# A change to a kernel

A Trainium2 kernel in raw Bass. Each change is traced through the code before it is run; then its result is given, and at the end why.

## The inputs

From the reference program:

~~~python
D_MODEL = 1024
BATCH = 1
SEQ = 512
DEPTH = 2
CHUNK = 128
D_SGU = D_MODEL
SGU_GROUPS = 8
SGU_GC = D_SGU // SGU_GROUPS
D_POOL = D_MODEL
POOL_WINDOWS = (2, 4, 8, 16)
POOL_GROUPS = len(POOL_WINDOWS)
POOL_GC = D_POOL // POOL_GROUPS
D_CONV = D_MODEL
CONV_WIDTH = 31
N_BRANCH = 3
D_FF = -(-8 * D_MODEL // (3 * 256)) * 256
EPS = 1e-6
OFF_U = 0
OFF_V = OFF_U + D_SGU
OFF_POOL = OFF_V + D_SGU
OFF_GLU = OFF_POOL + D_POOL
OFF_GATE = OFF_GLU + 2 * D_CONV
D_IN = OFF_GATE + N_BRANCH * D_MODEL
kernel_name = "hybrid_sgu_pool_conv_adaln_block"
_drawn_inputs = setup_inputs
def setup_inputs(seed: int = 0) -> dict:
    key = jax.random.key(seed)
    ks = jax.random.split(key, 32)
    L, D = DEPTH, D_MODEL
    def nrm(k, shape, scale):
        return jax.random.normal(k, shape, dtype=jnp.float32) * scale
    return {
        "x": nrm(ks[0], (BATCH, SEQ, D), 1.0),
        "c": nrm(ks[1], (BATCH, D), 1.0),
        "w_ada": nrm(ks[2], (L, D, 6 * D), 0.5 * D ** -0.5),
        "b_ada": nrm(ks[3], (L, 6 * D), 0.01),
        "g_mix": 1.0 + nrm(ks[4], (L, D), 0.1),
        "w_in": nrm(ks[5], (L, D, D_IN), D ** -0.5),
        "b_in": nrm(ks[6], (L, D_IN), 0.01),
        "sgu_ln_g": 1.0 + nrm(ks[7], (L, D_SGU), 0.1),
        "sgu_ln_b": nrm(ks[8], (L, D_SGU), 0.01),
        "sgu_w_s": nrm(ks[9], (L, SGU_GROUPS, CHUNK, CHUNK), 0.5 * CHUNK ** -0.5),
        "sgu_b_s": 1.0 + nrm(ks[10], (L, SGU_GROUPS, CHUNK), 0.1),
        "w_pa": nrm(ks[11], (L, D_SGU, D), D_SGU ** -0.5),
        "pool_w": nrm(ks[12], (L, POOL_GROUPS, POOL_GC, POOL_GC), POOL_GC ** -0.5),
        "pool_scale": 1.0 + nrm(ks[13], (L, D_POOL), 0.1),
        "w_pb": nrm(ks[14], (L, D_POOL, D), D_POOL ** -0.5),
        "conv_w": nrm(ks[15], (L, CONV_WIDTH, D_CONV), CONV_WIDTH ** -0.5),
        "conv_b": nrm(ks[16], (L, D_CONV), 0.01),
        "conv_ln_g": 1.0 + nrm(ks[17], (L, D_CONV), 0.1),
        "conv_ln_b": nrm(ks[18], (L, D_CONV), 0.01),
        "w_pc": nrm(ks[19], (L, D_CONV, D), D_CONV ** -0.5),
        "w_out": nrm(ks[20], (L, D, D), D ** -0.5),
        "g_ffn": 1.0 + nrm(ks[21], (L, D), 0.1),
        "w_ffn_in": nrm(ks[22], (L, D, 2 * D_FF), D ** -0.5),
        "w_ffn_out": nrm(ks[23], (L, D_FF, D), D_FF ** -0.5),
        "g_final": 1.0 + nrm(ks[24], (D,), 0.1),
    }
def setup_inputs(seed=0):
    import zlib
    import numpy as np
    out = dict(_drawn_inputs(seed))
    spreads = {}
    factors = {'b_ada': 3.554,
     'b_in': 8.0,
     'sgu_ln_g': 8.0,
     'sgu_ln_b': 64.0,
     'sgu_b_s': 3.361,
     'conv_b': 8.0,
     'conv_ln_g': 3.247,
     'conv_ln_b': 42.214,
     'pool_scale': 3.109}
    for name, (base, spread) in spreads.items():
        noise = np.random.default_rng([zlib.crc32(name.encode()), seed]).standard_normal(out[name].shape)
        drawn = base * np.exp(spread * noise) if base else spread * noise
        out[name] = __import__('jax').numpy.asarray(drawn.astype(out[name].dtype))
    for name, factor in factors.items():
        out[name] = (out[name] * factor).astype(out[name].dtype)
    return out
~~~

## The kernel

This version passes the check below. Parts that the changes do not touch are left out, as marked.

~~~python
import concourse.bass as bass
from concourse import mybir
import numpy as np
from contextlib import ExitStack
P = 128
D = 1024
S = 512
HS = S // 2
DEPTH = 2
CT = D // P
D_FF = 2816
FT = D_FF // P
TAPS = 31
PAD = TAPS - 1
WINDOWS = (2, 4, 8, 16)
WMAX = max(WINDOWS)
EPS = 1e-6
UC = 1024
UNIT, at = {}, 0
for stage, n in (("V", 8), ("A", 16), ("U", 8), ("BRA", 16), ("P", 8), ("POOL", 2), ("BRB", 16),
                 ("BRC", 16), ("OUT", 8), ("FI", 2 * FT), ("FO", FT)):
    UNIT[stage] = at
    at += n
UNITS = at
RING = 4
RAW = 2
def bases(*counts):
    out, n = {}, 0
    for name, k in counts:
        out[name] = n
        n += k
    return out, n
ACT_EVAC, N_ACT_EVAC = bases(("A", 8), ("U", 8), ("BRA", 8), ("P", 8), ("BRB", 8), ("BRC", 8), ("FI", FT))
DVE_EVAC, N_DVE_EVAC = bases(("V", 8), ("A", 8), ("U", 8), ("BRA", 8), ("BRB", 8), ("BRC", 8), ("OUT", 12), ("FO", 16))
SPLIT, N_SPLIT = bases(("N1", 16), ("U", 8), ("P", 8), ("POOL", 8), ("C", 8), ("BRC", 8), ("N2", 16), ("FI", FT))
SQ, N_SQ = bases(("C", 8), ("OUT", 12), ("FO", 16))
FO_B = (6, 0, 1, 2, 3, 4, 5, 7)
ADA_HALVES = 12
PRO_DVE = 5
ADA_CHUNKS = 4 * ADA_HALVES
A_TAPS = (0, 12, 20, 28, 36, 44, 57, 70, 74)
U_TAPS = A_TAPS[-1]
BRA_TAPS = (114, 127, 140, 153, 166, 179, 192, 205, 210)
P_TAPS = (210, 212, 214, 216, 218, 219, 220, 221, 222)
BRB_TAPS = (222, 229, 236, 242, 8 * TAPS)
DVE_STEPS = 382
COL, N_COL = bases(("g_mix", 8), ("b_in", 64), ("g_ffn", 8), ("conv_b", 8), ("conv_g", 8), ("conv_lb", 8),
                   ("pool_scale", 8), ("conv_w", 8 * TAPS))
FIX, N_FIX = bases(("b_ada", 48 * DEPTH + 16), ("g_final", 8), ("c", 8), ("eps", 1), ("head", 4 * WMAX),
                   ("ident", P), ("ones", P), ("mean", P))
BT = {"u": 0, "v": 8, "p": 16, "a": 24, "ag": 32, "gate": 40}
GT_M, SH_F, SC_F, GT_F, SH_M, SC_M = (8 * j for j in range(6))
class Sem:
    def __init__(self, handle, per_layer=0, start=0, unit=1):
        self.h, self.per, self.start, self.unit = handle, per_layer, start, unit
    def at(self, layer, n):
        assert not isinstance(n, int) or n + self.start > 0
        return (layer * self.per + (n + self.start)) * self.unit
class Steps:
    def __init__(self, eng, sem):
        self.eng, self.sem, self.layer, self.n, self.loop = eng, sem, 0, 0, None
    def did(self, ins):
        ins.then_inc(self.sem.h, 1)
        self.n += 1
    def settle(self):
        n = self.n if self.loop is None else self.loop + self.n
        self.eng.wait_ge(self.sem.h, self.sem.at(self.layer, n))
def trunk(nc, xT, fixed, cols, rows, ws, w_ada, weights, out):
    f32, f32r = mybir.dt.float32, mybir.dt.float32r
    ALU, ACT = mybir.AluOpType, mybir.ActivationFunctionType
    AX = mybir.AxisListType
    ds = bass.ds
    top = [1152]
    def aligned(n):
        return -(-n // 32) * 32
    def place(name, width, dt=f32, offset=None):
        if offset is None:
            offset = top[0]
            top[0] += aligned(4 * width)
        return nc.alloc_sbuf_tensor_at(name, [P, width], dt, offset=offset), offset
# ... lines 81 to 91 left out
    atmp, _ = place("atmp", 2 * S)
    dtmp, _ = place("dtmp", 2 * S)
    sq, _ = place("sq", 2 * S)
    ssum, _ = place("ssum", S)
    rstd, _ = place("rstd", S)
    col, _ = place("col", N_COL)
    fix, _ = place("fix", N_FIX)
# ... lines 99 to 104 left out
    FREE = FT - 2 * CT
    OPA, OPB = (FREE, 0), (FREE + CT, CT)
    gap = lo_at + 4 * 2 * CT * S
    assert gap + 4 * 2 * FREE * S == hi_at + 4 * FREE * S
    ZW = PAD + S
# ... lines 110 to 115 left out
    PW = WMAX - 1 + S
# ... lines 117 to 122 left out
    psum = nc.alloc_psum_tensor("psum", [P, 8 * 512], f32)
    def bank(b):
        return psum[:, 512 * b:512 * b + 512]
    def tile(t, k, w=S):
        return t[:, k * w:(k + 1) * w]
    def half(t, k, f, w=S):
        return t[:, k * w + f * HS:k * w + (f + 1) * HS]
    def half3(t, k0, k1, f):
        return t[:, :].rearrange("p (k t) -> p k t", k=CT)[:, k0:k1, f * HS:(f + 1) * HS]
    def c1(t, k):
        return t[:, k:k + 1]
    ident = fix[:, FIX["ident"]:FIX["ident"] + P]
    ones = fix[:, FIX["ones"]:FIX["ones"] + P]
    mean = fix[:, FIX["mean"]:FIX["mean"] + P]
    eps = c1(fix, FIX["eps"])
    ctx = ExitStack()
    with ctx:
        def sem(name, per_layer=0, start=0, unit=1):
            return Sem(ctx.enter_context(nc.semaphore(name)), per_layer, start, unit)
# ... lines 142 to 152 left out
        std_ready = sem("std_ready", 6, 2)
# ... lines 154 to 160 left out
        stat_ready = sem("stat_ready", 6, 2)
# ... lines 162 to 166 left out
        x_lo = sem("x_lo", N_SPLIT)
        sq_added = sem("sq_added", N_SQ, 8 + 2)
        zsum_ready = sem("zsum_ready", 1)
        centered = sem("centered", 8)
        vstat_ready = sem("vstat_ready", 4)
        v_ready = sem("v_ready", 4)
        added = sem("added", 8)
        ada_used = sem("ada_used", ADA_CHUNKS, 2)
        ada_read = sem("ada_read", ADA_HALVES, 4)
        pro_acc_ready = sem("pro_acc_ready")
        dve_step = sem("dve_step", DVE_STEPS)
        last_std = sem("last_std")
        y_ready = sem("y_ready")
        block = ctx.enter_context(nc.Block())
        @block.sync
        def _(sp):
            sp.dma_start(fix[:, :], fixed[:, :]).then_inc(fix_in.h, 16)
            for h in range(3):
                if h == 2:
                    sp.dma_start(x[:, :], xT[:, :]).then_inc(x_in.h, 16)
                sp.dma_start(pro_raw[h][:, :].rearrange("p (c n) -> p c n", c=4),
                             w_ada[4 * h:4 * h + 4, :, :].rearrange("c p n -> p c n")).then_inc(pro_in[h].h, 16)
            for c in range(4):
                if c == 2:
                    for u in range(RAW):
                        sp.dma_start(tile(raw, u, UC), weights[u, :, :]).then_inc(raw_in[u].h, 16)
                sp.dma_start(tile(pro_raw[3], c, UC), w_ada[12 + c, :, :]).then_inc(pro_in[3 + c].h, 16)
            with sp.Fori(0, DEPTH) as layer:
                sp.dma_start(col[:, :], cols[ds(layer, 1), :, :].rearrange("a p n -> p (a n)")).then_inc(col_in.h, 16)
                def load_unit(i, c):
                    sp.wait_ge(w_lo_done.h, w_lo_done.at(layer, i * 4 + (c - RAW + 1)))
                    sp.dma_start(tile(raw, c % RAW, UC), weights[ds(layer * UNITS + (i * 4 + c), 1), :, :]
                                 .rearrange("a p n -> p (a n)")).then_inc(raw_in[c % RAW].h, 16)
                def load_ada(c):
                    i, k, m = c
                    sp.wait_ge(ada_used.h, ada_used.at(layer, i * m + (k - 1)))
                    sp.dma_start(tile(ada_raw, k % 2, UC), w_ada[ds(layer * ADA_CHUNKS + (i * m + (k + 16)), 1), :, :]
                                 .rearrange("a p n -> p (a n)")).then_inc(ada_in[k % 2].h, 16)
                for c in (2, 3):
                    load_unit(0, c)
                for r in range(4):
                    sp.dma_start(tile(bc, r, D), rows[ds(layer * 4 + r, 1), :].to_broadcast([P, D])).then_inc(layer_in.h, 16)
                sp.dma_start(wsT[:, :], ws[ds(layer, 1), :, :].rearrange("a p n -> p (a n)")).then_inc(layer_in.h, 16)
                with sp.Fori(0, 14) as i:
                    for c in range(4):
                        load_unit(i, 4 + c)
                with sp.Fori(0, 4) as i:
                    for c in range(4):
                        if c % 2 == 0:
                            load_ada((i, c // 2, 2))
                        load_unit(i, 60 + c)
                for c in (76, 77):
                    load_unit(0, c)
                with sp.Fori(0, 4) as i:
                    for c in range(4):
                        load_ada((i, 8 + c, 4))
                        load_unit(i, 78 + c)
                for c, chunks in ((94, (24,)), (95, (25, 26)), (96, (27,)), (97, (28, 29)), (98, (30, 31)), (99, ()),
                                  (100, ()), (101, ())):
                    for k in chunks:
                        load_ada((0, k, 4))
                    load_unit(0, c)
                with sp.Fori(0, 8) as i:
                    for c in range(4):
                        if c % 2 == 0:
                            load_ada((i, 32 + c // 2, 2))
                        load_unit(i, 102 + c)
                with sp.Fori(0, 8) as i:
                    for c in range(4):
                        load_unit(i, 134 + c)
            pieces = ((0, 0, 4), (0, 4, 8), (1, 0, 4), (1, 4, 6), (1, 6, 8))
            for f, k0, k1 in pieces:
                sp.wait_ge(y_ready.h, f * CT + k1)
                sp.dma_start(half3(out, k0, k1, f), half3(x, k0, k1, f)).then_inc(out_done.h, 16)
            sp.wait_ge(out_done.h, 16 * len(pieces))
        @block.gpsimd
        def _(pool):
            pool.sem_inc(w_lo_done.h, RAW)
            pool.sem_inc(sq_added.h, 2)
            def low_part(i, c, layer):
                s = c % RING
                pool.wait_ge(w_hi_done.h, w_hi_done.at(layer, i * 4 + (c + 1)))
                pool.tensor_tensor(tile(wlo, s, UC), tile(raw, c % RAW, UC), tile(whi, s, UC).bitcast(f32),
                                   ALU.subtract).then_inc(w_lo_done.h, 1)
            for k in range(CT):
                pool.wait_ge(sq_ready.h, k + 1)
                if k == 0:
                    pool.tensor_copy(ssum[:, :], tile(sq, 0)).then_inc(sq_added.h, 1)
                else:
                    pool.wait_ge(sq_added.h, k + 2)
                    pool.tensor_tensor(ssum[:, :], ssum[:, :], tile(sq, k % 2), ALU.add).then_inc(sq_added.h, 1)
            for c in range(2):
                low_part(0, c, 0)
            with pool.Fori(0, DEPTH) as layer:
                for c in range(2, 9):
                    low_part(0, c, layer)
                pool.wait_ge(layer_in.h, layer_in.at(layer, 5))
                low_part(0, 9, layer)
                w3 = wsT[:, :].rearrange("p (g t) -> p g t", g=8)
                pool.affine_select(out=w3, in_=w3, compare_op=ALU.is_ge, fill=0.0, base=0,
                                   pattern=[[0, 8], [1, P]], channel_multiplier=-1).then_inc(ws_masked.h, 1)
                with pool.Fori(0, (UNITS - 8) // 4) as i:
                    for c in range(4):
                        low_part(i, 10 + c, layer)
        @block.scalar
        def _(act):
            A = nc.scalar.activation
            act.wait_ge(fix_in.h, 16)
            A(cact[:, :], fix[:, FIX["c"]:FIX["c"] + CT], ACT.Silu).then_inc(c_ready.h, 1)
            act.wait_ge(x_in.h, 16)
            for k in range(CT):
# ... lines 278 to 280 left out
            def std(layer, n_stat, f):
                act.wait_ge(stat_ready.h, stat_ready.at(layer, n_stat))
                A(half(rstd, 0, f), half(bank(6), 0, f), ACT.Sqrt, bias=eps).then_inc(std_ready.h, 1)
            def weight_hi(i, c, layer):
                act.wait_ge(raw_in[c % RAW].h, raw_in[c % RAW].at(layer, i * 2 + (c // 2 + 1)))
                act.wait_ge(unit_done.h, unit_done.at(layer, i * 4 + (c - RING + 1)))
                nc.scalar.copy(tile(whi, c % RING, UC), tile(raw, c % RAW, UC)).then_inc(w_hi_done.h, 1)
# ... lines 288 to 290 left out
            weight_hi(0, 1, 0)
            with act.Fori(0, DEPTH) as layer:
                def unit_is_done(i, c):
                    act.wait_ge(unit_done.h, unit_done.at(layer, i * 4 + (c + 1)))
                def split_hi(hi, t, stage, k):
                    act.wait_ge(val_ready.h, val_ready.at(layer, SPLIT[stage] + k + 1))
                    nc.scalar.copy(tile(hi, t), tile(dtmp, k % 2)).then_inc(x_hi.h, 1)
                def norm_half(f, shift, stage):
                    for k in range(CT):
                        e = f * CT + k
                        act.wait_ge(val_ready.h, val_ready.at(layer, SPLIT[stage] + e + 1))
                        A(half(h_hi, k, f), tile(dtmp, e % 4, HS), ACT.Identity, bias=c1(ada, shift + k)).then_inc(x_hi.h, 1)
                def square(src, stage, e, f=None):
                    act.wait_ge(sq_added.h, sq_added.at(layer, SQ[stage] + e - 1))
                    A(tile(sq, e % 2) if f is None else half(sq, e % 2, f), src, ACT.Square).then_inc(sq_ready.h, 1)
# ... lines 306 to 340 left out
                def gate(branch, stage, n):
                    A(tile(atmp, n % 2), bank((UNIT[stage] + 2 * n) % 4), ACT.Sigmoid,
                      bias=c1(col, COL["b_in"] + BT["gate"] + 8 * branch + n)).then_inc(act_evac.h, 1)
# ... lines 344 to 368 left out
                for n in range(8):
                    u = UNIT["BRB"] + 2 * n
                    if n == 6:
                        act.wait_ge(stat_ready.h, stat_ready.at(layer, 2))
                        A(rstd[:, :], bank(6), ACT.Sqrt, bias=eps).then_inc(std_ready.h, 1)
                        weight_hi(0, u + 4, layer)
                        for k in range(CT):
                            act.wait_ge(val_ready.h, val_ready.at(layer, SPLIT["C"] + k + 1))
                            if k >= 2:
                                act.wait_ge(x_lo.h, x_lo.at(layer, SPLIT["C"] + k - 1))
                            A(tile(sq, k % 2), tile(dtmp, k % 2), ACT.Silu, bias=c1(col, COL["conv_lb"] + k)).then_inc(silu_ready.h, 1)
                            act.wait_ge(silu_ready.h, silu_ready.at(layer, k + 1))
                            nc.scalar.copy(tile(mid_hi, OPA[0] + k), tile(sq, k % 2)).then_inc(x_hi.h, 1)
# ... lines 382 to 409 left out
                def square_half(stage, e, n, f):
                    act.wait_ge(dve_evac.h, dve_evac.at(layer, DVE_EVAC[stage] + e + 1))
                    square(half(x, n, f), stage, e, f)
# ... lines 413 to 415 left out
                for k in range(CT):
                    if k in (0, 2, 6):
                        weight_hi(0, UNIT["FI"] + (0, 2, 6).index(k), layer)
                    act.wait_ge(val_ready.h, val_ready.at(layer, SPLIT["N2"] + k + 1))
                    A(half(h_hi, k, 0), tile(dtmp, k % 4, HS), ACT.Identity, bias=c1(ada, SH_F + k)).then_inc(x_hi.h, 1)
                for n in range(4, 8):
                    square_half("OUT", 4 + n, n, 1)
                weight_hi(0, UNIT["FI"] + 3, layer)
                std(layer, 4, 1)
                norm_half(1, SH_F, "N2")
                with act.Fori(0, FT // 2) as i:
                    for k in range(2):
                        c = UNIT["FI"] + 2 * k
# ... lines 429 to 432 left out
                        act.wait_ge(val_ready.h, val_ready.at(layer, i * 2 + (SPLIT["FI"] + k + 1)))
                        nc.scalar.copy(mid_hi[:, ds((i * 2 + k) * S, S)], tile(dtmp, k)).then_inc(x_hi.h, 1)
                        weight_hi(i, c + 5, layer)
                for c in range(146, 148):
                    weight_hi(0, c, layer)
                with act.Fori(0, 4) as i:
                    for c in range(4):
                        weight_hi(i, 148 + c, layer)
# ... lines 441 to 450 left out
        def _(dve):
            V = nc.vector
            steps = Steps(dve, dve_step)
            def did(ins):
                steps.did(ins)
            def then(ins):
                steps.did(ins)
                steps.settle()
            def add_square(layer, stage, e, f=None, first=False):
                n = SQ[stage] + e
                dve.wait_ge(sq_ready.h, sq_ready.at(layer, n + 1))
                total, square = (ssum[:, :], tile(sq, e % 2)) if f is None else (half(ssum, 0, f), half(sq, e % 2, f))
                if first:
                    V.tensor_copy(total, square).then_inc(sq_added.h, 1)
                else:
                    dve.wait_ge(sq_added.h, sq_added.at(layer, n))
                    V.tensor_tensor(total, total, square, ALU.add).then_inc(sq_added.h, 1)
            def ada_finish(scratch, layer, n, at_col, bias_at, settle=True, b=4):
                dve.wait_ge(ada_ready.h, ada_ready.at(layer, n + 1))
                r3 = scratch.rearrange("p (c n) -> p c n", c=4)
                V.tensor_tensor(r3, bank(b).rearrange("p (c n) -> p c n", c=4),
                                ident.rearrange("p (a n) -> p a n", a=1).to_broadcast([P, 4, P]), ALU.mult).then_inc(ada_read.h, 1)
                dve.wait_ge(ada_read.h, ada_read.at(layer, n + 1))
                then(V.reduce_sum(ada[:, ds(at_col, 4)], r3, AX.X))
                did(V.tensor_tensor(ada[:, ds(at_col, 4)], ada[:, ds(at_col, 4)], fix[:, ds(bias_at, 4)], ALU.add))
                if settle:
                    steps.settle()
            dve.wait_ge(fix_in.h, 16)
            dve.sem_inc(ada_used.h, 2)
            dve.wait_ge(c_ready.h, 1)
            for h in range(4):
                acc = tile(pro_acc, h)
                for k in range(PRO_DVE):
                    if h == 3 and k % 2 == 0:
                        dve.wait_ge(pro_in[3 + k // 2].h, 16)
                    elif k == 0:
                        dve.wait_ge(pro_in[h].h, 16)
                    w = tile(pro_raw[h], k)
                    if k == 0:
                        then(V.tensor_scalar(acc, w, c1(cact, k), None, ALU.mult))
                    elif k < PRO_DVE - 1:
                        then(V.scalar_tensor_tensor(out=acc, in0=w, scalar=c1(cact, k), in1=acc, op0=ALU.mult, op1=ALU.add))
                    else:
                        V.scalar_tensor_tensor(out=acc, in0=w, scalar=c1(cact, k), in1=acc,
                                               op0=ALU.mult, op1=ALU.add).then_inc(pro_acc_ready.h, 1)
                if h:
                    ada_finish(tile(atmp, 0), 0, h - 1 - 4, SH_M + 4 * (h - 1), FIX["b_ada"] + 4 * (h - 1), b=4 + (h - 1) % 2)
            dve.wait_ge(std_ready.h, std_ready.at(0, -1))
            then(V.reciprocal(half(rstd, 0, 0), half(rstd, 0, 0)))
            ada_finish(tile(atmp, 0), 0, -1, SH_M + 12, FIX["b_ada"] + 12, b=5)
            dve_step.start = steps.n
            steps.n = 0
            with dve.Fori(0, DEPTH) as layer:
                steps.layer = layer
                def unit_is_done(i, c):
                    dve.wait_ge(unit_done.h, unit_done.at(layer, i * 4 + (c + 1)))
                def split_lo(val, hi, lo, stage, k):
                    dve.wait_ge(x_hi.h, x_hi.at(layer, SPLIT[stage] + k + 1))
                    V.tensor_tensor(lo, val, hi.bitcast(f32), ALU.subtract).then_inc(x_lo.h, 1)
                def slot_is_split(stage, k):
                    if SPLIT[stage] + k >= 2:
                        dve.wait_ge(x_lo.h, x_lo.at(layer, SPLIT[stage] + k - 1))
                def ada_chunk(i, k, m):
                    dve.wait_ge(ada_in[k % 2].h, ada_in[k % 2].at(layer, i * (m // 2) + (k // 2 + 1)))
                    w0, w1 = (ada_raw[:, k % 2 * UC + 512 * j:k % 2 * UC + 512 * (j + 1)] for j in range(2))
                    kt = 2 * (k % 4)
                    if k % 4 == 0:
                        then(V.tensor_scalar(ada_acc[:, :], w0, c1(cact, kt), None, ALU.mult))
                    else:
                        dve.wait_ge(ada_used.h, ada_used.at(layer, i * m + k))
                        then(V.scalar_tensor_tensor(out=ada_acc[:, :], in0=w0, scalar=c1(cact, kt), in1=ada_acc[:, :],
                                                    op0=ALU.mult, op1=ALU.add))
                    V.scalar_tensor_tensor(out=ada_acc[:, :], in0=w1, scalar=c1(cact, kt + 1), in1=ada_acc[:, :],
                                           op0=ALU.mult, op1=ALU.add).then_inc(ada_used.h, 1)
                def finish(n, settle=True):
                    ada_finish(rstd[:, :], layer, n, 4 * n, layer * 48 + (FIX["b_ada"] + 16 + 4 * n), settle)
                def gains(g, scale):
                    then(V.tensor_scalar(gain[:, :], ada[:, scale:scale + CT], 1.0, None, ALU.add))
                    then(V.tensor_tensor(gain[:, :], gain[:, :], g, ALU.mult))
                def norm_half(f, shift, stage, between=None):
                    for k in range(CT + 2):
                        if k < CT:
                            e = SPLIT[stage] + f * CT + k
                            if e >= 4:
                                dve.wait_ge(x_lo.h, x_lo.at(layer, e - 3))
                            V.scalar_tensor_tensor(out=tile(dtmp, k % 4, HS), in0=half(x, k, f), scalar=c1(gain, k),
                                                   in1=half(rstd, 0, f), op0=ALU.mult, op1=ALU.mult).then_inc(val_ready.h, 1)
                        if k >= 2:
                            dve.wait_ge(x_hi.h, x_hi.at(layer, SPLIT[stage] + f * CT + k - 1))
                            V.scalar_tensor_tensor(out=half(h_lo, k - 2, f), in0=tile(dtmp, (k - 2) % 4, HS),
                                                   scalar=c1(ada, shift + k - 2), in1=half(h_hi, k - 2, f).bitcast(f32),
                                                   op0=ALU.add, op1=ALU.subtract).then_inc(x_lo.h, 1)
                        if between and k < CT:
                            between(k)
                def half_reciprocal(layer_, n_std, f):
                    dve.wait_ge(std_ready.h, std_ready.at(layer_, n_std))
                    then(V.reciprocal(half(rstd, 0, f), half(rstd, 0, f)))
                def half_update(psum_half, n, f, gate):
                    V.scalar_tensor_tensor(out=half(x, n, f), in0=psum_half, scalar=c1(ada, gate + n), in1=half(x, n, f),
                                           op0=ALU.mult, op1=ALU.add).then_inc(dve_evac.h, 1)
                def conv_taps(first, last):
                    for n in range(first, last):
                        j, k = divmod(n, TAPS)
                        z = zc[:, j * ZW + k:j * ZW + k + S]
                        w = c1(col, COL["conv_w"] + j * TAPS + k)
                        if k == 0:
                            then(V.tensor_scalar(bank(7), z, w, c1(col, COL["conv_b"] + j), ALU.mult, ALU.add))
                        elif k < TAPS - 1:
                            then(V.scalar_tensor_tensor(out=bank(7), in0=z, scalar=w, in1=bank(7), op0=ALU.mult, op1=ALU.add))
                        else:
                            then(V.scalar_tensor_tensor(out=z, in0=z, scalar=w, in1=bank(7), op0=ALU.mult, op1=ALU.add))
                            if j == 1:
                                did(V.tensor_tensor(ssum[:, :], zc[:, PAD:ZW], z, ALU.add))
                            elif 1 < j < CT - 1:
                                did(V.tensor_tensor(ssum[:, :], ssum[:, :], z, ALU.add))
                            elif j == CT - 1:
                                V.tensor_tensor(ssum[:, :], ssum[:, :], z, ALU.add).then_inc(zsum_ready.h, 1)
                dve.wait_ge(col_in.h, col_in.at(layer, 1))
                gains(col[:, COL["g_mix"]:COL["g_mix"] + CT], SC_M)
                norm_half(0, SH_M, "N1")
                half_reciprocal(layer, 0, 1)
                norm_half(1, SH_M, "N1")
# ... lines 573 to 579 left out
                for tt in range(4):
                    for h in range(2):
                        dve.wait_ge(v_gelu.h, v_gelu.at(layer, 4 * h + tt + 1))
                        did(V.bn_stats(vbn[:, (2 * tt + h) * 6:(2 * tt + h + 1) * 6],
                                       vtok[:, tt * D + h * 512:tt * D + h * 512 + 512]))
                steps.settle()
                did(V.memset(z3[:, :, 0:PAD], 0.0))
                for tt in range(4):
# ... lines 588 to 605 left out
                for g in range(8):
# ... lines 607 to 612 left out
                    slot_is_split("U", g)
                    V.tensor_tensor(tile(dtmp, g % 2), tile(sq, g % 2), tile(atmp, g % 2), ALU.mult).then_inc(val_ready.h, 1)
                    conv_taps(U_TAPS + 5 * g, U_TAPS + 5 * (g + 1))
                    split_lo(tile(dtmp, g % 2), tile(mid_hi, OPA[0] + g), tile(mid_lo, OPA[1] + g), "U", g)
                for n in range(8):
                    u = UNIT["BRA"] + 2 * n
                    dve.wait_ge(act_evac.h, act_evac.at(layer, ACT_EVAC["BRA"] + n + 1))
                    unit_is_done(0, u + 1)
                    V.tensor_tensor(tile(merged, n), bank((u + 1) % 4), tile(atmp, n % 2), ALU.mult).then_inc(dve_evac.h, 1)
                    conv_taps(*BRA_TAPS[n:n + 2])
                then(V.memset(ptmp[:, :].rearrange("p (a t) -> p a t", a=2)[:, :, 0:WMAX - 1], 0.0))
                for k in range(8):
                    win = WINDOWS[k // 2]
                    src = ptmp[:, k % 2 * PW:(k % 2 + 1) * PW]
                    dve.wait_ge(act_evac.h, act_evac.at(layer, ACT_EVAC["P"] + k + 1))
                    have, span, b = src, 1, 0
                    while span < win:
                        span *= 2
                        lo = WMAX - 1 - (win - span)
                        nxt = wsum[:, b * PW:(b + 1) * PW]
                        then(V.tensor_tensor(nxt[:, lo:PW], have[:, lo:PW], have[:, lo - span // 2:PW - span // 2], ALU.add))
                        have, b = nxt, 1 - b
                    head = have[:, WMAX - 1:WMAX - 1 + WMAX]
                    hd = FIX["head"] + k // 2 * WMAX
                    then(V.tensor_tensor(head, head, fix[:, hd:hd + WMAX], ALU.mult))
                    slot_is_split("P", k)
                    V.scalar_tensor_tensor(out=tile(dtmp, k % 2), in0=have[:, WMAX - 1:PW], scalar=1.0 / win,
                                           in1=src[:, WMAX - 1:PW], op0=ALU.mult, op1=ALU.subtract).then_inc(val_ready.h, 1)
                    conv_taps(*P_TAPS[k:k + 2])
                    split_lo(tile(dtmp, k % 2), tile(mid_hi, OPB[0] + k), tile(mid_lo, OPB[1] + k), "P", k)
                for k in range(8):
                    unit_is_done(0, UNIT["POOL"] + k // 4)
                    if k >= 2:
                        split_lo(tile(dtmp, k % 2), tile(mid_hi, OPB[0] + k - 2), tile(mid_lo, OPB[1] + k - 2), "POOL", k - 2)
                    slot_is_split("POOL", k)
                    V.tensor_scalar(tile(dtmp, k % 2), bank(k % 7), c1(col, COL["pool_scale"] + k), None,
                                    ALU.mult).then_inc(val_ready.h, 1)
                for k in (6, 7):
                    split_lo(tile(dtmp, k % 2), tile(mid_hi, OPB[0] + k), tile(mid_lo, OPB[1] + k), "POOL", k)
                for n in range(8):
                    def branch_b():
                        u = UNIT["BRB"] + 2 * n
                        dve.wait_ge(act_evac.h, act_evac.at(layer, ACT_EVAC["BRB"] + n + 1))
                        unit_is_done(0, u + 1)
                        V.tensor_tensor(tile(atmp, n % 2), bank((u + 1) % 4), tile(atmp, n % 2), ALU.mult).then_inc(dve_evac.h, 1)
                        dve.wait_ge(dve_evac.h, dve_evac.at(layer, DVE_EVAC["BRB"] + n + 1))
                        V.tensor_tensor(tile(merged, n), tile(merged, n), tile(atmp, n % 2), ALU.add).then_inc(added.h, 1)
                    if n == 6:
                        ada_chunk(0, 6, 8)
                        dve.wait_ge(std_ready.h, std_ready.at(layer, 2))
                        then(V.reciprocal(rstd[:, :], rstd[:, :]))
                        for k in range(CT + 2):
                            if k >= 2:
                                split_lo(tile(sq, k % 2), tile(mid_hi, OPA[0] + k - 2), tile(mid_lo, OPA[1] + k - 2), "C", k - 2)
                            if k < CT:
                                V.scalar_tensor_tensor(out=tile(dtmp, k % 2), in0=z3[:, k, PAD:ZW], scalar=c1(col, COL["conv_g"] + k),
                                                       in1=rstd[:, :], op0=ALU.mult, op1=ALU.mult).then_inc(val_ready.h, 1)
                        ada_chunk(0, 7, 8)
                    branch_b()
                    if n < 4:
                        ada_chunk(0, n, 8)
                        conv_taps(*BRB_TAPS[n:n + 2])
                    if n == 4:
                        dve.wait_ge(stat_ready.h, stat_ready.at(layer, 1))
                        for k in range(CT + 2):
                            if k < CT:
                                V.tensor_tensor(z3[:, k, PAD:ZW], z3[:, k, PAD:ZW], bank(6), ALU.subtract).then_inc(centered.h, 1)
                            if k >= 2:
                                add_square(layer, "C", k - 2, first=k == 2)
                        finish(0)
                        ada_chunk(0, 4, 8)
                    if n == 5:
                        ada_chunk(0, 5, 8)
                for n in range(8):
                    u = UNIT["BRC"] + 2 * n
                    if n % 2 == 0:
                        finish(1 + n // 2)
                    ada_chunk(0, 8 + 2 * n, 48)
                    if n % 2:
                        ada_chunk(0, 9 + 2 * n, 48)
                    dve.wait_ge(act_evac.h, act_evac.at(layer, ACT_EVAC["BRC"] + n + 1))
                    unit_is_done(0, u + 1)
                    V.tensor_tensor(tile(atmp, n % 2), bank((u + 1) % 4), tile(atmp, n % 2), ALU.mult).then_inc(dve_evac.h, 1)
                    dve.wait_ge(dve_evac.h, dve_evac.at(layer, DVE_EVAC["BRC"] + n + 1))
                    slot_is_split("BRC", n)
                    V.tensor_tensor(tile(dtmp, n % 2), tile(merged, n), tile(atmp, n % 2), ALU.add).then_inc(val_ready.h, 1)
                    split_lo(tile(dtmp, n % 2), tile(mid_hi, OPB[0] + n), tile(mid_lo, OPB[1] + n), "BRC", n)
                    if n % 2 == 0:
                        ada_chunk(0, 9 + 2 * n, 48)
                finish(5)
                for n in range(4):
                    u = UNIT["OUT"] + n
                    unit_is_done(0, u)
                    V.scalar_tensor_tensor(out=tile(x, n), in0=bank(u % 4), scalar=c1(ada, GT_M + n), in1=tile(x, n),
                                           op0=ALU.mult, op1=ALU.add).then_inc(dve_evac.h, 1)
                    if n == 3:
                        finish(6)
                    for k in ((24, 25), (26, 27), (), (28, 29))[n]:
                        ada_chunk(0, k, 48)
                    add_square(layer, "OUT", n, first=n == 0)
                for n in range(4, 8):
                    u = UNIT["OUT"] + n
                    dve.wait_ge(out_half.h, out_half.at(layer, n - 3))
                    half_update(half(bank(u % 4), 0, 0), n, 0, GT_M)
                    if n == 4:
                        gains(col[:, COL["g_ffn"]:COL["g_ffn"] + CT], SC_F)
                    add_square(layer, "OUT", n, 0)
                half_reciprocal(layer, 3, 0)
                def rest_of_x(k):
                    if k % 2:
                        n = 4 + k // 2
                        unit_is_done(0, UNIT["OUT"] + n)
                        half_update(half(bank((UNIT["OUT"] + n) % 4), 0, 1), n, 1, GT_M)
                norm_half(0, SH_F, "N2", rest_of_x)
                for n in range(4, 8):
                    add_square(layer, "OUT", 4 + n, 1)
                half_reciprocal(layer, 4, 1)
                norm_half(1, SH_F, "N2")
                for k in (30, 31):
                    ada_chunk(0, k, 48)
                def ffn_pair(i, k, m):
                    c = UNIT["FI"] + 2 * k
                    dve.wait_ge(act_evac.h, act_evac.at(layer, i * m + (ACT_EVAC["FI"] + k + 1)))
                    dve.wait_ge(unit_done.h, unit_done.at(layer, i * (2 * m) + (c + 2)))
                    dve.wait_ge(x_lo.h, x_lo.at(layer, i * m + (SPLIT["FI"] + k - 1)))
                    V.tensor_tensor(tile(dtmp, k % 2), bank((c + 1) % 4), tile(atmp, k % 2), ALU.mult).then_inc(val_ready.h, 1)
                    dve.wait_ge(x_hi.h, x_hi.at(layer, i * m + (SPLIT["FI"] + k + 1)))
                    V.tensor_tensor(mid_lo[:, ds((i * m + k) * S, S)], tile(dtmp, k % 2),
                                    mid_hi[:, ds((i * m + k) * S, S)].bitcast(f32), ALU.subtract).then_inc(x_lo.h, 1)
                with dve.Fori(0, 4) as i:
                    steps.loop, inside = i * 6, steps.n
                    n = 7
                    ada_finish(rstd[:, :], layer, i + n, i * 4 + 4 * n, layer * 48 + (i * 4 + (FIX["b_ada"] + 16 + 4 * n)))
                    for k in range(4):
                        ada_chunk(i, 32 + k, 4)
                        ffn_pair(i, k, 4)
                    assert steps.n - inside == 6
                    steps.loop, steps.n = None, inside + 4 * 6
                finish(11, settle=False)
                with dve.Fori(0, 3) as i:
                    for k in range(2):
                        ffn_pair(i, 16 + k, 2)
                steps.settle()
                for e in range(16):
                    f, n = (0, e) if e < 8 else (1, FO_B[e - 8])
# ... lines 758 to 770 left out
            for f in range(2):
                if f:
                    dve.wait_ge(std_ready.h, std_ready.at(DEPTH, 0))
                    V.reciprocal(half(rstd, 0, 1), half(rstd, 0, 1)).then_inc(last_std.h, 1)
                    dve.wait_ge(last_std.h, 1)
                for k in range(CT):
                    V.scalar_tensor_tensor(out=half(x, k, f), in0=half(x, k, f), scalar=c1(fix, FIX["g_final"] + k),
                                           in1=half(rstd, 0, f), op0=ALU.mult, op1=ALU.mult).then_inc(y_ready.h, 1)
        @block.tensor
        def _(pe):
            pe.sem_inc(unit_done.h, RING)
            pe.wait_ge(fix_in.h, 16)
            def ada_sum(layer, n, acc):
                pe.wait_ge(ada_read.h, ada_read.at(layer, n))
                pe.matmul(bank(4), ones, acc, start=True, stop=True).then_inc(ada_ready.h, 1)
            def half_sum(layer, n_sq, f, n_std=None):
                pe.wait_ge(sq_added.h, sq_added.at(layer, n_sq))
                if n_std is not None:
                    pe.wait_ge(std_ready.h, std_ready.at(layer, n_std))
                pe.matmul(half(bank(6), 0, f), mean, half(ssum, 0, f), start=True, stop=True).then_inc(stat_ready.h, 1)
            pe.wait_ge(c_ready.h, 1)
            for h in range(4):
# ... lines 793 to 797 left out
                pe.wait_ge(pro_acc_ready.h, h + 1)
                pe.matmul(bank(4 + h % 2), ones, tile(pro_acc, h), start=False, stop=True).then_inc(ada_ready.h, 1)
                if h == 2:
                    half_sum(0, 0, 0)
                    half_sum(0, 0, 1, -1)
            with pe.Fori(0, DEPTH) as layer:
                def unit_is_split(i, c):
                    pe.wait_ge(w_lo_done.h, w_lo_done.at(layer, i * 4 + (c + 1)))
                def passes(hi, lo, whi_, wlo_, stationary):
                    for a, b in ((hi, whi_), (lo, whi_), (hi, wlo_)):
                        yield (a, b) if stationary else (b, a)
# ... lines 809 to 825 left out
                H = (h_hi, h_lo, 0, 0)
                opa = (mid_hi, mid_lo, *OPA)
                opb = (mid_hi, mid_lo, *OPB)
                def channel_sum(wait, n):
                    pe.wait_ge(wait.h, n)
                    pe.matmul(bank(6), mean, ssum[:, :], start=True, stop=True).then_inc(stat_ready.h, 1)
                def v_unit(h, q, tts, ready=None):
                    for j in range(2):
                        kt = 2 * q + j
                        if ready is not None:
                            pe.wait_ge(x_lo.h, x_lo.at(layer, SPLIT["N1"] + ready + kt + 1))
                        w = slice(q * UC + j * 512, q * UC + (j + 1) * 512)
                        for tt in tts:
                            t = slice(kt * S + tt * P, kt * S + (tt + 1) * P)
                            for m, (st, mv) in enumerate(passes(h_hi[:, t], h_lo[:, t], whi[:, w], wlo[:, w], True)):
                                mm = pe.matmul(bank(4 * h + tt), st, mv, start=(kt == 0 and m == 0), stop=(kt == 7 and m == 2))
                    return mm
# ... lines 843 to 850 left out
                for c in range(4):
                    unit(0, UNIT["A"] + c, H, free=(dve_evac, DVE_EVAC["V"] + c + 1))
                with pe.Fori(0, 3) as i:
                    for c in range(4):
                        f = (act_evac, i * 2 + (ACT_EVAC["A"] + c // 2 + 1)) if c % 2 == 0 else (dve_evac, i * 2 + (DVE_EVAC["A"] + c // 2 + 1))
                        unit(i, UNIT["A"] + 4 + c, H, free=f)
                pe.wait_ge(ws_masked.h, ws_masked.at(layer, 1))
                for g in range(8):
# ... lines 859 to 861 left out
                    for tt in range(4):
                        mm = pe.matmul(psum[:, (4 + g % 2) * 512 + tt * P:(4 + g % 2) * 512 + (tt + 1) * P],
                                       vtok[:, tt * D + g * P:tt * D + (g + 1) * P], wsT[:, g * P:(g + 1) * P], start=True, stop=True)
                    mm.then_inc(mixed_ready.h, 1)
                    if g < 4:
# ... lines 867 to 883 left out
                branch("BRA", (0, 0), opa, SPLIT["U"], [(act_evac, ACT_EVAC["U"] + 5 + c) for c in range(4)])
                with pe.Fori(0, 3) as i:
                    branch("BRA", (i, 1), opa, SPLIT["U"])
                for c in range(4):
# ... lines 888 to 912 left out
                def mean_sum():
                    channel_sum(zsum_ready, zsum_ready.at(layer, 1))
                def variance_sum():
                    channel_sum(sq_added, sq_added.at(layer, SQ["C"] + 8))
                def half_vector(n):
                    def f():
                        pe.wait_ge(ada_used.h, ada_used.at(layer, 4 * n + 4))
                        ada_sum(layer, n, ada_acc[:, :])
                    return f
# ... lines 922 to 939 left out
                def ffn_units(i, m, k):
                    for c in range(4):
                        if c % 2 == 0:
                            f = (act_evac, i * (2 * m) + (ACT_EVAC["FI"] + 2 * k - 1 + c // 2))
                        else:
                            f = (val_ready, i * (2 * m) + (SPLIT["FI"] + 2 * k - 1 + c // 2))
                        unit(i * m if m > 1 else i, UNIT["FI"] + 4 * k + c, H, free=f)
# ... lines 947 to 956 left out
                ffn_units(0, 1, 1)
                with pe.Fori(0, 3) as i:
                    pe.wait_ge(ada_used.h, ada_used.at(layer, i * 4 + 36))
                    ada_sum(layer, i + 8, ada_acc[:, :])
# ... lines 961 to 963 left out
                ada_sum(layer, 11, ada_acc[:, :])
                with pe.Fori(0, 3) as i:
                    ffn_units(i, 1, 8)
                def ff_matmuls(kt, s, n, first, last, f=None):
                    w = slice(s * UC + n * P, s * UC + (n + 1) * P)
                    t = ds(kt * S, S) if f is None else slice(kt * S + f * HS, kt * S + (f + 1) * HS)
                    for m, (st, mv) in enumerate(passes(mid_hi[:, t], mid_lo[:, t], whi[:, w], wlo[:, w], False)):
                        mm = pe.matmul(bank(n) if f is None else half(bank(n), 0, f), st, mv, start=(first and m == 0), stop=(last and m == 2), skip_group_check=(f == 1))
                    return mm
                def ff_unit(i, k, first=False):
# ... lines 974 to 984 left out
                    mm.then_inc(unit_done.h, 1)
                ff_unit(0, 0, first=True)
                ff_unit(0, 1)
                with pe.Fori(0, 4) as i:
                    for k in range(4):
                        ff_unit(i, 2 + k)
                pe.wait_ge(x_lo.h, x_lo.at(layer, SPLIT["FI"] + FT))
                def ff_half(n, ks, f):
                    for k in ks:
                        mm = ff_matmuls(FT - 4 + k, k, n, False, k == 3, f)
                    return mm
# ... lines 996 to 1021 left out
def _tiles(w, n0, n):
    k = w.shape[0] // P
    return w[:, n0:n0 + n * P].reshape(k, P, n, P).transpose(2, 1, 0, 3).reshape(n, P, k * P)
def _pairs(a, b):
    return np.stack([a, b], axis=1).reshape(-1, P, UC)
def _columns(v):
    return v.reshape(-1, P).T
def kernel(x, c, w_ada, b_ada, g_mix, w_in, b_in, sgu_ln_g, sgu_ln_b, sgu_w_s, sgu_b_s, w_pa, pool_w, pool_scale,
           w_pb, conv_w, conv_b, conv_ln_g, conv_ln_b, w_pc, w_out, g_ffn, w_ffn_in, w_ffn_out, g_final):
    import concourse.bacc as bacc
    from concourse import mybir as _mybir
    from concourse.bass_utils import run_bass_kernel_spmd as run
    (x, c, w_ada, b_ada, g_mix, w_in, b_in, sgu_ln_g, sgu_ln_b, sgu_w_s, sgu_b_s, w_pa, pool_w, pool_scale,
     w_pb, conv_w, conv_b, conv_ln_g, conv_ln_b, w_pc, w_out, g_ffn, w_ffn_in, w_ffn_out, g_final) = (
        np.asarray(a) for a in (x, c, w_ada, b_ada, g_mix, w_in, b_in, sgu_ln_g, sgu_ln_b, sgu_w_s, sgu_b_s, w_pa,
                                pool_w, pool_scale, w_pb, conv_w, conv_b, conv_ln_g, conv_ln_b, w_pc, w_out, g_ffn,
                                w_ffn_in, w_ffn_out, g_final))
# ... lines 1039 to 1056 left out
    a = w_ada.reshape(DEPTH, 4, 2, P, 6, 2, 512).transpose(0, 4, 5, 1, 3, 2, 6).reshape(DEPTH, 6, 8, P, UC)
    b = b_ada.reshape(DEPTH, 6, D)
    order = [(0, 0), (0, 1)]
    for l in range(DEPTH):
# ... lines 1061 to 1077 left out
    for name, arr in (("xT", xT), ("fixed", fixed), ("cols", cols), ("rows", rows), ("ws", ws), ("w_ada", ada_stream),
                      ("weights", weights)):
        arrays[name + "_in"] = np.ascontiguousarray(arr)
        args.append(nc.dram_tensor(name + "_in", arr.shape, _mybir.dt.float32, kind="ExternalInput").ap())
    args.append(nc.dram_tensor("y_out", (P, CT * S), _mybir.dt.float32, kind="ExternalOutput").ap())
# ... lines 1083 to 1087 left out
~~~

## The check

Each version is built for the chip and then run in the instruction-level simulator with its race detector on. The run must end, and the outputs must be finite and agree with the reference within bounds. A version can fail by a data race, a semaphore race, a deadlock, NaN or inf, wrong values, a read of memory that it has not written, or a refusal by the build. The simulator fills memory that was never written with NaN and refuses most reads of bytes that still belong to an earlier tile.

## Change 1, to the kernel above

~~~diff
--- before.py
+++ after.py
@@ -210,12 +210,14 @@
                 with sp.Fori(0, 14) as i:
                     for c in range(4):
                         load_unit(i, 4 + c)
-                with sp.Fori(0, 4) as i:
+                with sp.Fori(0, 3) as i:
                     for c in range(4):
                         if c % 2 == 0:
                             load_ada((i, c // 2, 2))
                         load_unit(i, 60 + c)
-                for c in (76, 77):
+                for c in range(72, 78):
+                    if c in (74, 76):
+                        load_ada((0, 6 + (c - 74) // 2, 4))
                     load_unit(0, c)
                 with sp.Fori(0, 4) as i:
                     for c in range(4):
@@ -522,8 +524,8 @@
                                                     op0=ALU.mult, op1=ALU.add))
                     V.scalar_tensor_tensor(out=ada_acc[:, :], in0=w1, scalar=c1(cact, kt + 1), in1=ada_acc[:, :],
                                            op0=ALU.mult, op1=ALU.add).then_inc(ada_used.h, 1)
-                def finish(n, settle=True):
-                    ada_finish(rstd[:, :], layer, n, 4 * n, layer * 48 + (FIX["b_ada"] + 16 + 4 * n), settle)
+                def finish(n, settle=True, scratch=rstd[:, :]):
+                    ada_finish(scratch, layer, n, 4 * n, layer * 48 + (FIX["b_ada"] + 16 + 4 * n), settle)
                 def gains(g, scale):
                     then(V.tensor_scalar(gain[:, :], ada[:, scale:scale + CT], 1.0, None, ALU.add))
                     then(V.tensor_tensor(gain[:, :], gain[:, :], g, ALU.mult))
@@ -658,7 +660,6 @@
                         dve.wait_ge(dve_evac.h, dve_evac.at(layer, DVE_EVAC["BRB"] + n + 1))
                         V.tensor_tensor(tile(merged, n), tile(merged, n), tile(atmp, n % 2), ALU.add).then_inc(added.h, 1)
                     if n == 6:
-                        ada_chunk(0, 6, 8)
                         dve.wait_ge(std_ready.h, std_ready.at(layer, 2))
                         then(V.reciprocal(rstd[:, :], rstd[:, :]))
                         for k in range(CT + 2):
@@ -667,7 +668,8 @@
                             if k < CT:
                                 V.scalar_tensor_tensor(out=tile(dtmp, k % 2), in0=z3[:, k, PAD:ZW], scalar=c1(col, COL["conv_g"] + k),
                                                        in1=rstd[:, :], op0=ALU.mult, op1=ALU.mult).then_inc(val_ready.h, 1)
-                        ada_chunk(0, 7, 8)
+                        for c in (6, 7):
+                            ada_chunk(0, c, 8)
                     branch_b()
                     if n < 4:
                         ada_chunk(0, n, 8)
@@ -679,7 +681,7 @@
                                 V.tensor_tensor(z3[:, k, PAD:ZW], z3[:, k, PAD:ZW], bank(6), ALU.subtract).then_inc(centered.h, 1)
                             if k >= 2:
                                 add_square(layer, "C", k - 2, first=k == 2)
-                        finish(0)
+                        finish(0, scratch=tile(dtmp, 0))
                         ada_chunk(0, 4, 8)
                     if n == 5:
                         ada_chunk(0, 5, 8)
~~~

### Trace

1. The hunks in order.
- `sp.Fori(0, 4)` becomes `sp.Fori(0, 3)`. It touches `raw`, `ada_raw`, `raw_in`, `ada_in`, `w_lo_done` and `ada_used`.
- `for c in (76, 77)` becomes `range(72, 78)`, with `load_ada((0, 6 + (c - 74) // 2, 4))` at 74 and 76.
- `finish` gains `scratch=rstd[:, :]` as a default.
- `ada_chunk(0, 6, 8)` leaves the head of `n == 6` on Vector.
- `for c in (6, 7): ada_chunk(0, c, 8)` replaces the single chunk 7 after the C loop.
- `finish(0)` uses `tile(dtmp, 0)`, bytes 0 to 2047 of `dtmp` per partition.

2. Does the sync queue still issue every unit and chunk once, in order? The loop over i=0..2 gives units 60..71. The chunks are `i * 2 + c // 2`: 0,1 at i=0, 2,3 at i=1, 4,5 at i=2. The static part gives units 72, 73, then chunk 6, units 74, 75, then chunk 7, units 76, 77. The next loop starts at chunk 8 and unit 78. The DRAM row for `(0, 6, 4)` is `layer * 48 + 22`; the old `(3, 0, 2)` gave `6 + 16 = 22`. Chunk 7 gives 23 both ways. The sequence within each stream is unchanged; only the interleaving moved.

3. Can a chunk load overwrite a slot still in use, or share a semaphore with a load in flight? The wait is `ada_used.at(layer, k - 1)`, with start 2 and 48 per layer. Chunk 6 in layer 0 waits for 7, which is the initial 2 plus five chunks, so chunk 4 in slot 0 has been consumed. Chunk 7 waits for 8, so chunk 5 in slot 1 has been consumed. In layer 1 the values are 55 and 56. Vector had waited for chunk 4's full `ada_in[0]` count before consuming it, so chunk 6 is the only DMA then in flight on that semaphore. This satisfies the Trainium skill's "DMA: Bandwidth & Descriptors" warning about two DMAs filling one count. The consumer waits are `k // 2 + 1` = 4 for both 6 and 7, as before.

4. Unit bases are BRB 58, BRC 74, OUT 90. Could the sync queue now block something Vector needs before it consumes chunk 6? At `n == 6`, Vector waits for `std_ready`, then runs the C loop, which needs `x_hi` from Scalar. Scalar runs `weight_hi(0, u + 4, layer)` with u=70, unit 74, before its Silu loop. That needs the load of unit 74, now behind chunk 6's load. Chunk 6's load needs only chunk 4 used, which happens in Vector's `n == 4` block. Before the change, unit 74 was behind chunk 7's load as well, so this dependency is looser. No cycle there.

5. Chunk 7 now loads behind units 74 and 75. Vector consumes it before `branch_b()` for n=6. Unit 75's load waits for the low part of unit 73, which waits for `w_hi_done` to count unit 73. That counter is filled in unit order, so unit 73 is rounded on Scalar before unit 74, hence before the Silu loop. Its slot needs unit 69 done. Can the Tensor queue sit before unit 69 waiting for chunk 7? `half_vector(1)` waits for `ada_used` at 8. Its place is left out. In the passing order chunk 7 also came after the C loop, which needs Scalar past `weight_hi` of 74, which needs `unit_done` for unit 70. So a terminating original puts that wait after unit 70. Unit 69 is not blocked by it.

6. The load of chunk 8 waits for chunk 6 used, now after the C loop rather than before. It stands ahead of unit 78. Do the C loop or chunks 6 and 7 need unit 78? They need units 74 and 75 at most and the activity of step 5. Units 76 and 77 precede chunk 8 in the queue. Closed by the order `load_unit(0, 77)` and then `load_ada((0, 8, 4))`.

7. Chunk arithmetic on Vector. Chunk 6 takes `kt = 2 * (6 % 4) = 4`, chunk 7 takes 6. Chunk 6 waits for `ada_used.at(layer, 6)` = 8 in layer 0, chunk 5's second operation. Chunk 7 waits for 9, chunk 6's second operation. `ada_acc` receives the same eight terms of half 1 in the same order. The overwriting chunk 8 still follows `finish(1)`, which waits for `ada_ready`. Each chunk's `then` adds one step, so neither `DVE_STEPS` nor any later settle count moves.

8. Does deletion of chunk 6 ahead of `std_ready` remove an ordering for the reciprocal? The reciprocal reads `rstd`, written by Scalar's Sqrt, and waits on `std_ready.at(layer, 2)` directly. Chunk 6 only touched `ada_raw`, `cact` and `ada_acc`. The wait that left with the block, on `ada_in[0]`, moved with it.

9. The new scratch: who last used `dtmp` slot 0 before `finish(0)` at n=4? POOL k=6 wrote it; Scalar's high copy read it, and Vector's `split_lo(... "POOL", k)` waited for `x_hi` before its own read. So the Scalar read is over. Vector's own read of k=6 signals `x_lo`. The BRB call is left out, but BRB consumes the POOL splits in `mid_lo`, and its units 58..67 finish before Vector passes `unit_is_done(0, u + 1)` at n=4. The multiply into scratch is also a later instruction on Vector, behind five whole branch products and many settled convolution steps. Between POOL and here no printed line writes `dtmp`.

10. Who uses slot 0 afterwards? The C loop at n=6 writes it with k=0. In `ada_finish`, the multiply increments `ada_read` and Vector waits for it, then `then(V.reduce_sum(...))` settles the reading, and `settle=True` settles the add. So write to read and read to overwrite are both closed by completion waits. Scalar's Silu reads only after `val_ready` for C k+1, which follows the new values. Scalar cannot see the scratch contents.

11. Is the operand legal? `tile(dtmp, 0)` is `[P, 512]` fp32 and rearranges to `[P, 4, 128]`, as `tile(atmp, 0)` does in the prologue. It is SBUF output with one PSUM input, bank 4, so the two-PSUM-input warning in the Trainium skill's "PSUM — Partial Sum Buffer" is not met. The default `rstd[:, :]` is evaluated inside the function body where `rstd` exists, so every other `finish` call keeps its scratch. `finish(11, settle=False)` still passes its value by name.

12. Does `rstd` lose an ordering from the removed scratch use? Scalar's Sqrt writes all of `rstd` at n=6. With the Vector scratch gone, one write and one read disappear from the n=4 window, so that neighbour only gets freer. The earlier normalisation reads fed `x_hi` and every later unit, so they lie behind Scalar's `stat_ready.at(layer, 2)` wait. PSUM bank 4 is still read once, behind `ada_ready`, and `ada_read` keeps its count for the Tensor queue.

13. Weighing: loads keep their sequence, the wait counts agree, and no new wait closes a cycle. The riskiest new access is the product written to `dtmp` slot 0 at n=4. It is closed before by the `x_hi` wait of `split_lo(..., "POOL", 6)` for Scalar's read and by the settled convolution steps for Vector's own read, and after by `then(V.reduce_sum(...))`. The left-out `branch` and `unit` lines leave a small remainder. The forecast is a pass.

Verdict before the run: it passes the check (chance of passing: 93 in 100).

### Result

The version passed the check.

## Why change 1 passed

A near version failed with a data race:

~~~text
RaceCondition: Single-core race (core 0)
WRITE(rstd_64) without proper synchronization with prior op READ(rstd_64) which is DVE instruction #494, but this WRITE is only synchronized with DVE instructions through #492.
Prior Instruction I-4579 : DVE TensorReduce wait:S[ada_read]>=R[DVE_tmp_4574] out=[dt.float32@ada_67_set:[[48, 128], [1, 4]]] in=[dt.float32@rstd_64_set:[[512, 128], [128, 4], [1, 128]]] op=AluOpType.add axis=AxisListType.X  update:S[dve_step]++1
[cut]
~~~

From that version to this one:

~~~diff
--- before.py
+++ after.py
@@ -525,6 +525,6 @@
                     V.scalar_tensor_tensor(out=ada_acc[:, :], in0=w1, scalar=c1(cact, kt + 1), in1=ada_acc[:, :],
                                            op0=ALU.mult, op1=ALU.add).then_inc(ada_used.h, 1)
-                def finish(n, settle=True):
-                    ada_finish(rstd[:, :], layer, n, 4 * n, layer * 48 + (FIX["b_ada"] + 16 + 4 * n), settle)
+                def finish(n, settle=True, scratch=rstd[:, :]):
+                    ada_finish(scratch, layer, n, 4 * n, layer * 48 + (FIX["b_ada"] + 16 + 4 * n), settle)
                 def gains(g, scale):
                     then(V.tensor_scalar(gain[:, :], ada[:, scale:scale + CT], 1.0, None, ALU.add))
@@ -682,5 +682,5 @@
                             if k >= 2:
                                 add_square(layer, "C", k - 2, first=k == 2)
-                        finish(0)
+                        finish(0, scratch=tile(dtmp, 0))
                         ada_chunk(0, 4, 8)
                     if n == 5:
~~~

The place most open to a break is the scratch of `finish(0)` at n == 4. Vector's multiply and reduce use it, while Scalar later writes all of `rstd` with `A(rstd[:, :], bank(6), ACT.Sqrt, bias=eps)`. That Sqrt waits only for `stat_ready`. The variance sum needs the eighth `add_square`, which Vector issues before `finish(0)`, so this wait says nothing about the reduce.

In the passing kernel the load order likely supplied the missing edge. `load_ada` of chunk 6 stood before unit 72 and waited for chunk 4 used, after `finish(0)` had settled. Scalar's rounding of units 72 and 73 needs those loads and likely precedes the Sqrt; the lines that place it are left out. The first hunk puts chunk 6's load behind unit 73, and unit 74 is rounded only after the Sqrt.

The near version's message shows the gap: the WRITE of `rstd_64` is ordered through Vector #492, but the TensorReduce reading `rstd_64` is #494. `finish(0, scratch=tile(dtmp, 0))` removes both Vector accesses to `rstd` there. Slot 0's Scalar reader has finished by `split_lo` for POOL k=6, and `then(V.reduce_sum(...))` settles the scratch before the C loop rewrites it. The rule comes from the message: a write on one engine needs a wait chain that covers another engine's earlier read.

The trace in hindsight. The forecast was right. Steps 9 and 10 decided it, by closing `dtmp` slot 0 before and after `finish(0)`. Step 12 saw that Vector's `rstd` accesses leave the n == 4 window. It did not see that moving the load of chunk 6 behind units 72 and 73 had removed their likely protection, so that the scratch change is required rather than merely harmless. Steps 5 and 9 rest partly on left-out lines: the place of `half_vector(1)` and the BRB call. The pass settles both doubts for the simulator, with no deadlock and no race on `dtmp`; the chip is not run.

To carry over. When DMA loads are reordered on an issuing queue, list what each moved load's wait had ordered indirectly for the loads behind it and their consumers, here Scalar's overwrite of a buffer that Vector borrows as scratch.
